# A change to a kernel

A Trainium2 kernel in Tile. Each change is traced through the code before it is run; then its result is given, and at the end why.

## The inputs

From the reference program:

~~~python
D_MODEL = 1024
BATCH = 1
SEQ = 1024
DEPTH = 1
GRID_W = 64
HEAD_DIM = 64
N_HEADS_DIL = 8
N_HEADS_NA = 8
WIDTH_DIL = N_HEADS_DIL * HEAD_DIM
WIDTH_NA = N_HEADS_NA * HEAD_DIM
DIL_PATTERNS = ((128, 1), (512, 4), (2048, 16))
QUERY_BLOCK = 64
NA_ROWS_MAX = 8
NA_COLS = 16
T5_BUCKETS = 32
T5_MAX_DISTANCE = 1024
D_FF = 2816
CONV_WIDTH = 3
RMS_EPS = 1e-6
IN_SPLITS = (WIDTH_DIL, WIDTH_DIL, WIDTH_DIL, WIDTH_NA, WIDTH_NA, WIDTH_NA, D_MODEL, D_MODEL)
IN_COLS = sum(IN_SPLITS)
kernel_name = "hybrid_dilated_neighbourhood_gated_encoder"
_drawn_inputs = setup_inputs
def setup_inputs(seed: int = 0) -> dict:
    key = jax.random.key(seed)
    ks = jax.random.split(key, 20)
    f32 = jnp.float32
    nrm = lambda k, shape, s: (jax.random.normal(k, shape, f32) * s)
    return {
        "x": nrm(ks[0], (BATCH, SEQ, D_MODEL), 1.0),
        "c": nrm(ks[1], (BATCH, D_MODEL), 1.0),
        "w_ada": nrm(ks[2], (DEPTH, D_MODEL, 6 * D_MODEL), D_MODEL ** -0.5),
        "b_ada": nrm(ks[3], (DEPTH, 6 * D_MODEL), 0.02),
        "g_mix": 1.0 + nrm(ks[4], (DEPTH, D_MODEL), 0.02),
        "w_in": nrm(ks[5], (DEPTH, D_MODEL, IN_COLS), D_MODEL ** -0.5),
        "rel_bias": nrm(ks[6], (T5_BUCKETS, N_HEADS_DIL), 0.5),
        "na_rpb": nrm(ks[7], (DEPTH, N_HEADS_NA, 2 * NA_ROWS_MAX - 1, 2 * NA_COLS - 1), 0.5),
        "w_branch_dil": nrm(ks[8], (DEPTH, WIDTH_DIL, D_MODEL), WIDTH_DIL ** -0.5),
        "w_branch_na": nrm(ks[9], (DEPTH, WIDTH_NA, D_MODEL), WIDTH_NA ** -0.5),
        "w_out": nrm(ks[10], (DEPTH, D_MODEL, D_MODEL), D_MODEL ** -0.5),
        "g_ffn": 1.0 + nrm(ks[11], (DEPTH, D_MODEL), 0.02),
        "w_up": nrm(ks[12], (DEPTH, D_MODEL, 2 * D_FF), D_MODEL ** -0.5),
        "conv_w": nrm(ks[13], (DEPTH, CONV_WIDTH, 2 * D_FF), CONV_WIDTH ** -0.5),
        "conv_b": nrm(ks[14], (DEPTH, 2 * D_FF), 0.01),
        "w_down": nrm(ks[15], (DEPTH, D_FF, D_MODEL), D_FF ** -0.5),
        "g_final": 1.0 + nrm(ks[16], (D_MODEL,), 0.02),
    }
def setup_inputs(seed=0):
    import zlib
    import numpy as np
    out = dict(_drawn_inputs(seed))
    spreads = {}
    factors = {'g_mix': 8.0, 'g_ffn': 4.053, 'conv_b': 21.502, 'g_final': 8.289}
    for name, (base, spread) in spreads.items():
        noise = np.random.default_rng([zlib.crc32(name.encode()), seed]).standard_normal(out[name].shape)
        drawn = base * np.exp(spread * noise) if base else spread * noise
        out[name] = __import__('jax').numpy.asarray(drawn.astype(out[name].dtype))
    for name, factor in factors.items():
        out[name] = (out[name] * factor).astype(out[name].dtype)
    return out
~~~

## The kernel

This version passes the check below. Parts that the changes do not touch are left out, as marked.

~~~python
import contextlib
import math
import itertools
import numpy as np
import concourse.bass as bass
from concourse import mybir
FT = mybir.dt.float32
FR = mybir.dt.float32r
AF = mybir.ActivationFunctionType
OP = mybir.AluOpType
PSUM = bass.MemoryType.PSUM
DRAM = bass.MemoryType.DRAM
S = 1024
D = 1024
KT = 8
FF = 22
EPS = 1e-6
NEG = -1e30
BIG = 3.0e38
G = 3
NA_T0 = (0, 2, 6, 10)
NA_NC = (6, 8, 8, 6)
def hybrid_encoder(tc, xT, c, w_ada, small, w_in, w_v, p1_bias, p23_bias, na_bias, ln2_mult, ident, w_br, w_out,
# ... lines 24 to 26 left out
    const = tc.alloc_tile_pool(name="const", bufs=1)
    wpool = tc.alloc_tile_pool(name="w", bufs=2)
    dram = tc.alloc_tile_pool(name="scr", bufs=1, space=DRAM)
    def f(ap):
        return ap.bitcast(FT)
    cpool = tc.alloc_tile_pool(name="consts", bufs=1, side="right")
    ada = cpool.tile([128, 120], FT, name="ada")[:, :48]
    cols = const.tile([128, 80], FT, name="cols")
    cs, ones, sig = cols[:, 0:8], cols[:, 8:9], cols[:, 16:24]
    am1, am2 = cols[:, 24:32], cols[:, 32:40]
    idt = const.tile([128, 128], FT, name="idt")
    sp.dma_start(idt, ident)
    sm = const.tile([128, 256], FT, name="sm")[:, :248]
# ... lines 40 to 43 left out
    def split(raw, hi, lo, lo_eng):
        act.activation(hi, raw, AF.Copy)
        lo_eng.tensor_tensor(lo, raw, f(hi), OP.subtract)
    def w_load(src):
        raw = wpool.tile([128, KT, 128], FT, name="wraw")
        sp.dma_start(raw, src)
        return raw
    def w_split(raw, lo_eng):
        hi = wpool.tile([128, KT, 128], FR, name="whi")
        lo = wpool.tile([128, KT, 128], FR, name="wlo")
        split(raw, hi, lo, lo_eng)
        return hi, lo
    def weights(src, lo_eng):
        return w_split(w_load(src), lo_eng)
    def product(psum, w, moving, k0=0, n=KT, ks=None):
        whi, wlo = w
        for k in ks or range(n):
            mhi, mlo = moving(k)
            pe.matmul(psum, whi[:, k0 + k], mhi, start=k == 0, stop=False)
            pe.matmul(psum, whi[:, k0 + k], mlo, start=False, stop=False)
            pe.matmul(psum, wlo[:, k0 + k], mhi, start=False, stop=k == n - 1)
    halves = [slice(0, 512), slice(512, 1024)]
    hpool = tc.alloc_tile_pool(name="h", bufs=1, side="right")
    h = {}
    def add_sums(pcol, sq, first, last, n=4):
        for t in range(n):
            pe.matmul(pcol[:, t:t + 1], sq[:, t * 128:(t + 1) * 128], ones, start=first and t == 0,
                      stop=last and t == n - 1, skip_group_check=True)
    def rstd_of(pcol, n):
        r = wpool.tile([128, 64], FT, name="rs", bufs=2)
        dve.tensor_scalar(r[:, :n], pcol[:, :n], 1.0 / D, EPS, OP.mult, OP.add)
        act.activation(r[:, :n], r[:, :n], AF.Sqrt)
        dve.reciprocal(r[:, :n], r[:, :n])
        return r
    def bcast(r, psum_pool, tag, n=4):
        pb = psum_pool.tile([128, 512], FT, name="pbc", tag=tag)
        for t in range(n):
            pe.transpose(pb[:, t * 128:(t + 1) * 128], r[:, t:t + 1].to_broadcast([128, 128]), idt)
        return pb
    def h_tile(dtype=FR):
        return hpool.tile([128, 512], dtype, name="h", bufs=32)
    xpool = tc.alloc_tile_pool(name="xs", bufs=4, side="right", reuse_waits="tile")
    def x_tile():
        return xpool.tile([128, S], FT, name="x")
    va_s = dram.tile([S, 512], FT, name="vas")
    va_b = dram.tile([9, 128, 512], FT, name="vab")
    vb_c = dram.tile([S, 512], FT, name="vbc")
    va_f = va_b.rearrange("j p n -> (j p) n")
    vb_s = [va_s[0:384], va_s[384:896], va_f[0:512], va_f[512:896]]
    g_scr = dram.tile([16, 128, S], FT, name="gs")
    o_scr = [dram.tile([4, 128, S], FT, name=n) for n in ("oa", "ob")]
    tpool = tc.alloc_tile_pool(name="tv", bufs=1, reuse_waits="tile")
    early = tc.alloc_tile_pool(name="early", bufs=1, reuse_waits="tile")
    ps = tc.alloc_tile_pool(name="ps0", bufs=1, space=PSUM, reuse_waits="tile")
    def t16(tag, dtype=FR):
        return tpool.tile([128, KT, 512], dtype, name=tag)
    def small_tile():
        return early.tile([128, 512], FT, name="mt", bufs=5)
    def bank(i):
        return ps.tile([128, 512], FT, name=f"b{i}")
    def ada_sums(parts, pa, start=True, stop=True):
        for i, (w, col) in enumerate(parts):
            n = w.shape[1] // 128
            for m in range(n):
                pe.matmul(pa[:, m:m + 1], w[:, m * 128:(m + 1) * 128], col, start=start and i + m == 0,
                          stop=stop and i == len(parts) - 1 and m == n - 1, skip_group_check=True)
        return pa
    def ada_rows(rows, n=KT):
        acc, out = (t[:, :rows[0].shape[1]] for t in (bank(6), small_tile()))
        last = min(n, KT - 1)
        for t in range(last + 1):
            dst = out if t == last else acc
            col = ones if t == n else cs[:, t:t + 1]
            if t == 0:
                dve.tensor_scalar(dst, rows[t], col, None, OP.mult)
            else:
                dve.scalar_tensor_tensor(dst, rows[t], col, acc, OP.mult, OP.add)
            yield out
    def ada_scaled(rows, n=0):
        for t in range(n, KT):
            act.activation(rows[t], rows[t], AF.Copy, scale=cs[:, t:t + 1])
            if t > n:
                pool.tensor_tensor(rows[n], rows[n], rows[t], OP.add)
            yield rows[n]
    def through(gen):
        for out in gen:
            pass
        return out
    def ada_load(j, tag):
        if tag:
            tile = t16(tag, FT)
            tiles = [tile[:, t:t + 2] for t in range(0, KT, 2)]
        else:
            tiles = [x_tile().rearrange("p (a b) -> p a b", a=2) for _ in range(4)]
        for i, t in enumerate(tiles):
            sp.dma_start(t, w_ada[j][:, 2 * i:2 * i + 2])
        return [t[:, i] for t in tiles for i in range(2)]
    def ada_halves():
        tile = t16("t0", FT).rearrange("p t n -> p (t n)")
        src = w_ada[0].rearrange("p t n -> p (t n)")
        for i in range(2):
            for t in range(2):
                cc = slice(2048 * i + 1024 * t, 2048 * i + 1024 * t + 1024)
                sp.dma_start(tile[:, cc], src[:, cc])
            yield [tile[:, 2048 * i + 256 * t:2048 * i + 256 * t + 256] for t in range(KT)]
    def ada_bias(j, pa):
        cc = slice(4 * j, 4 * j + 4)
        dve.tensor_tensor(ada[:, cc], pa[:, :4], b_ada[:, cc], OP.add)
    def ada_chunk(j, acc, b):
        ada_bias(j, ada_sums([(acc, ones)], bank(b)))
    def x_load(hf):
        x = []
        for kp in range(4):
            t = x_tile() if hf == 0 else wpool.tile([128, S], FT, name=("whi", "wlo")[kp % 2])
            sp.dma_start(t.rearrange("p (a b) -> p a b", a=2), xT[hf, kp])
            x += [t[:, 512 * i:512 * i + 512] for i in range(2)]
        return x
    def normed(x, k, pb):
        dve.tensor_tensor(x[k], x[k], pb, OP.mult)
    def modulated(x, hf, k):
        hi, lo = h[hf, k] = h_tile(), h_tile()
        t = bank(7)
        act.activation(t, x[k], AF.Identity, bias=ada[:, k:k + 1], scale=am1[:, k:k + 1])
        act.activation(hi, t, AF.Copy)
        return lambda: dve.tensor_tensor(lo, t, f(hi), OP.subtract)
    def warm(n):
        for _ in range(n):
            pe.matmul(idle, idt, idt, start=True, stop=True)
    def piece_bias(ks, pa):
        n = len(ks)
        ks = slice(ks[0], ks[-1] + 1)
        cc = [t[:, 0:16].rearrange("p (j k) -> p j k", j=2)[:, :, ks] for t in (ada, b_ada)]
        dve.tensor_tensor(cc[0], pa[:, :2 * n].rearrange("p (j i) -> p j i", j=2), cc[1], OP.add)
        dve.scalar_tensor_tensor(am1[:, ks], cc[0][:, 1], 1.0, g_mix[:, ks], OP.add, OP.mult)
    def raw_tile(br):
        return early.tile([128, 2, 512], FT, name="vraw", bufs=2) if br else \
            wpool.tile([128, 2, 512], FT, name="wraw")
    def v_load(br, kp):
        raw = raw_tile(br)
        sp.dma_start(raw, w_v[br, kp])
        return raw
    def v_split(raw, br, kp):
        for i in range(2):
            split(raw[:, i], vw[br][0][:, 2 * kp + i], vw[br][1][:, 2 * kp + i], pool)
    def v_products(br, hf, k, banks, ts=range(4)):
        hi, lo = vw[br]
        for t in ts:
            p = banks[t]
            hhi, hlo = (x[:, t * 128:t * 128 + 128] for x in h[hf, k])
            pe.matmul(p, hhi, hi[:, k], start=k == 0, stop=False, skip_group_check=True)
            pe.matmul(p, hlo, hi[:, k], start=False, stop=False, skip_group_check=True)
            pe.matmul(p, hhi, lo[:, k], start=False, stop=k == KT - 1, skip_group_check=True)
    def v_out(br, hf, banks):
        for t in list(banks)[::2]:
            vs = raw_tile(br)
            for i in range(2):
                act.activation(vs[:, i], banks[t + i], AF.Copy)
            r0 = hf * 512 + t * 128
            sp.dma_start((va_s, vb_c)[br][r0:r0 + 256].rearrange("(a p) n -> p a n", p=128), vs)
    def va_chunks(cc):
        v4 = va_s.rearrange("(r t) n -> r t n", r=4)[:, :, cc]
        for r in range(4):
            sp.dma_start(va_b[1:8, 32 * r:32 * r + 32, cc], v4[r, 16:240].rearrange("(j p) n -> j p n", p=32))
        for j, t0 in ((0, 0), (8, 240)):
            sp.dma_start(va_b[j, 0:64, cc].rearrange("(r p) n -> r p n", r=4), v4[:, t0:t0 + 16])
    act.activation(sig, cs, AF.Sigmoid)
    dve.tensor_tensor(cs, cs, sig, OP.mult)
    with tc.manual_schedule(engines={e.engine for e in (sp, act, dve, pool, pe)}):
        x = [x_load(0)]
        halves0 = ada_halves()
        pieces = [((0,), next(halves0))]
        sp.dma_start(sm, small)
        rows, raws = {}, [[v_load(br, 0) for br in range(2)]]
        pieces.append(((1,), next(halves0)))
        next(halves0, None)
        for j in range(1, 4):
            pieces.append(((2 * j, 2 * j + 1), ada_load(j, ("t0", "t1")[j % 2])))
# ... lines 221 to 242 left out
        for _ in range(3):
            next(summed)
        through(ada_scaled(pieces[0][1], 6))
        r = wpool.tile([128, 64], FT, name="rs", bufs=2)
        dve.tensor_scalar(r[:, :4], pcol[:, :4], 1.0 / D, EPS, OP.mult, OP.add)
        act.activation(r[:, :4], r[:, :4], AF.Sqrt)
        next(summed)
        dve.reciprocal(r[:, :4], r[:, :4])
        warm(2)
        pb = ps.tile([128, 512], FT, name="pbc", tag="b5")
        def broadcast():
            for t in range(4):
                pe.transpose(pb[:, t * 128:(t + 1) * 128], r[:, t:t + 1].to_broadcast([128, 128]), idt)
# ... lines 256 to 259 left out
        pbs = early.tile([128, 512], FT, name="pbs")
# ... lines 261 to 269 left out
        for p, (ks, _) in enumerate(pieces):
# ... lines 271 to 275 left out
            for k in ks:
                low = modulated(x[0], 0, k)
                for _ in range(2):
                    next(summed)
                low()
            if p == 0:
# ... lines 282 to 313 left out
        pb = ps.tile([128, 512], FT, name="pbc", tag="b2")
        scaled, summed = ada_scaled(rows[5]), ada_rows(rows[6])
        lows, qk_raw, ended = [], [], {}
        def second(k):
            if k < KT:
                normed(x[1], k, pb)
            if k > 1:
                lows.pop(0)()
                ended[6] = next(summed)
            if 0 < k <= KT:
                lows.append(modulated(x[1], 1, k - 1))
                ended[5] = next(scaled)
        broadcast()
        for k in range(KT):
# ... lines 328 to 372 left out
    qkpool = tc.alloc_tile_pool(name="qk", bufs=3, reuse_waits="tile")
    ps_g = tc.alloc_tile_pool(name="psg", bufs=2, space=PSUM, reuse_waits="tile")
    def qk_tiles(br, pr, ws=None):
        qt, kt = ((0, 4), (12, 16))[br]
        qs = [qkpool.tile([128, S], FR, name="qs") for _ in range(2)]
        ks = [qkpool.tile([128, S], FR, name="ks") for _ in range(2)]
        kl = [qkpool.tile([128, S], FR, name="kl") for _ in range(2)]
        qb = []
        def q_half(hf, w, p=None):
            cols = halves[hf]
            if p is None:
                p = ps_g.tile([128, 512], FT, name="pj")
# ... lines 385 to 388 left out
            for i in range(2):
# ... lines 390 to 394 left out
                act.activation(d[a], pp[a], AF.Copy)
                dve.tensor_tensor(d[b], pp[a], f(d[a]), OP.subtract)
        def q_windows(p, w, hf):
            whi, wlo = w
            for k in range(KT):
                mhi, mlo = (t.rearrange("p (r w c t) -> p r c w t", r=2, w=16, c=4) for t in h[hf, k])
                for x, (ww, m) in enumerate(((whi, mhi), (whi, mlo), (wlo, mhi))):
                    for r in range(2):
                        pe.matmul(p[:, 256 * r:256 * r + 256], ww[:, k], m[:, r], start=k + x + r == 0,
                                  stop=k == KT - 1 and x == 2, skip_group_check=True)
        def q_blocks():
            for i in range(2):
                q = qkpool.tile([128, S], FR, name="qb", bufs=2)
                for r in range(4):
                    pool.tensor_scalar(q.rearrange("p (b r j) -> p r b j", b=8, r=4)[:, r],
                                       f(qs[i][:, 256 * r:256 * r + 256]).rearrange("p (b j) -> p b j", b=8), 1.0, None,
                                       OP.mult)
                qb.append(q)
        def k_half(hf, w, p=None):
            cols = halves[hf]
            if p is None:
                p = ps_g.tile([128, 512], FT, name="pj")
                product(p, w, lambda k: h[hf, k])
            for i in range(2):
# ... lines 419 to 424 left out
                act.activation(kh[a], pp[a], AF.Copy, scale=0.125)
                dve.scalar_tensor_tensor(ll[a], pp[a], 0.125, f(kh[a]), OP.mult, OP.subtract)
        def k_copies():
            for i in range(2):
                a, b = slice(64 * i, 64 * i + 64), slice(64 - 64 * i, 128 - 64 * i)
                for t in (ks[i], kl[i]):
                    sp.dma_start(f(t[b]), f(t[a]))
# ... lines 432 to 448 left out
    def va_load(head, vr):
        cc = slice(64 * head, 64 * head + 64)
        sp.dma_start(vr[:, 0:8], va_s.rearrange("(t p) n -> p t n", p=128)[:, :, cc])
        sp.dma_start(vr[:, 8:15], va_b[1:8].rearrange("j p n -> p j n")[:, :, cc])
        for x_, j in ((0, 0), (64, 8)):
            sp.dma_start(vr[x_:x_ + 64, 15], va_b[j, 0:64, cc])
    def vb_load(head, vr):
        cc = slice(64 * head, 64 * head + 64)
        for cb in range(4):
            n = NA_NC[cb]
            sp.dma_start(vr[:16 * n, 4 * cb:4 * cb + 4], vb_s[cb].rearrange("(g p) n -> p g n", g=4)[:, :, cc])
    def v_tile(load, head, parts):
        vv = sm_pool.tile([128, 16, 128], FR, name="vv")
        lo = vv[:, :, 64:128]
        load(head, f(lo))
        for m, cs_ in parts:
            act.activation(vv[:m, cs_, 0:64], f(lo[:m, cs_]), AF.Copy)
            pool.tensor_tensor(lo[:m, cs_], f(lo[:m, cs_]), f(vv[:m, cs_, 0:64]), OP.subtract)
        return vv
    def vb_chunks(cc):
        for cb in range(4):
            t0, n = NA_T0[cb], NA_NC[cb]
            for r in range(4):
                sp.dma_start(vb_s[cb].rearrange("(w t r) n -> r w t n", r=4, t=n)[r, :, :, cc],
                             vb_c[256 * r:256 * r + 256, cc].rearrange("(w t) n -> w t n", t=16)[:, t0:t0 + n])
    ps_l = tc.alloc_tile_pool(name="psl", bufs=2, space=PSUM, reuse_waits="tile")
    ps_a = tc.alloc_tile_pool(name="psa", bufs=2, space=PSUM, reuse_waits="tile")
    sm_pool = tc.alloc_tile_pool(name="sm", bufs=2, reuse_waits="tile")
    lnm = sm_pool.tile([128, 384], FT, name="lnm", bufs=1)
    sp.dma_start(lnm, ln2_mult)
    def dil_inputs(head):
        bt = sm_pool.tile([128, 896], FT, name="bias", bufs=2)
        sp.dma_start(bt[:, 0:512], p1_bias[head])
        sp.dma_start(bt[:, 512:896], p23_bias[head])
        pool.tensor_tensor(bt[:, 512:896], bt[:, 512:896], lnm, OP.add)
        return bt, v_tile(va_load, head, ((128, slice(0, 16)),))
    early_inputs = [dil_inputs(head) for head in range(2)]
    qk = qk_tiles(0, 0, qk_w)
    def finish_o(po, dst):
        act.activation(dst, po[64:128], AF.Copy)
        dve.tensor_tensor(dst, po[0:64], dst, OP.add)
    def block_chunks(b):
        if b == 0:
            return (16, None), 256
        if b == 7:
            return (None, 208), 0
        return (32 * b - 16, 32 * b + 16), 128
    def attend_dil(pr, qk, work):
        qs, ks, kl, qb = qk
        u = [work.tile([128, S], FT, name=n) for n in ("u1", "u23")]
        st = sm_pool.tile([128, 2, 4, 8], FT, name="st")
        for i in range(2):
# ... lines 501 to 503 left out
            def window(t, t0, n=1):
                if t0 is None:
                    return t.rearrange("p (r x t) -> p x r t", r=4, x=16)[:, 0:16:15]
                return t.rearrange("p (r t) -> p r t", r=4)[:, :, t0:t0 + 32 * n].rearrange("p r (c t) -> p c r t", c=n)
            def softmax(d, bias, pp, mi, li):
                dve.tensor_tensor_reduce(pp, d, bias, -1.0, BIG, OP.add, OP.min, mi)
                act.activation(pp, pp, AF.Exp, bias=mi, scale=-1.0, accum_out=li)
            def split_t(pt):
                th, tl = work.tile([128, 512], FR, name="th", bufs=3), work.tile([128, 512], FR, name="tl", bufs=3)
                act.activation(th, pt, AF.Copy)
                dve.tensor_tensor(tl, pt, f(th), OP.subtract)
                return th, tl
            for r in range(4):
                s = ps_l.tile([128, 512], FT, name="S")
                P = sm_pool.tile([128, 2, 256], FT, name="P", bufs=5)
# ... lines 519 to 526 left out
                pt = ps_a.tile([128, 512], FT, name="T")
# ... lines 528 to 532 left out
                if r % 2 == 0:
                    po = ps_a.tile([128, 512], FT, name="O")
# ... lines 535 to 543 left out
            for n, bs in enumerate(((0, 7), (1, 2), (3, 4), (5, 6))):
                s = ps_l.tile([128, 512], FT, name="S")
                P = sm_pool.tile([128, 2, 256], FT, name="P", bufs=5)
# ... lines 547 to 558 left out
                for js in ([grp] if n < 3 else [(4, 5), (6, 7)]):
                    pt = ps_a.tile([128, 512], FT, name="T")
# ... lines 561 to 569 left out
                    for j in js:
# ... lines 571 to 573 left out
                        for part in parts:
                            z = part[0] // 4
                            fresh = po[z] is None
                            if fresh:
                                po[z] = ps_a.tile([128, 512], FT, name="O")
# ... lines 579 to 587 left out
        xs = work.tile([128, 2, 2, 8], FT, name="xs")
# ... lines 589 to 591 left out
        fa = work.tile([128, 2, 2, 8], FT, name="fa")
        fb = work.tile([128, 2, 2, 8], FT, name="fb")
        fl = work.tile([128, 2, 8], FT, name="fl")
        dve.tensor_tensor(fl, st[:, :, 0], xs[:, :, 0], OP.min)
        dve.tensor_tensor(fa[:, 0], fl, st[:, :, 0], OP.subtract)
        dve.tensor_tensor(fa[:, 1], fl, xs[:, :, 0], OP.subtract)
        act.activation(fa, fa, AF.Exp)
        dve.tensor_tensor(fb[:, 0], fa[:, 0], st[:, :, 1], OP.mult)
# ... lines 600 to 604 left out
        fx = work.tile([128, 2, 8], FT, name="fx")
# ... lines 606 to 608 left out
        for g, fac in ((0, fa[:, 0]), (1, fx)):
            for z in range(2):
                fw = sm_pool.tile([128, 4, 2, 64], FT, name="P", bufs=5)
                act.activation(fw, fac[:, :, 4 * z:4 * z + 4].rearrange("p i b -> p b i")
                               .rearrange("p b (i o) -> p b i o", o=1).to_broadcast([128, 4, 2, 64]), AF.Copy)
                pt = ps_a.tile([128, 512], FT, name="T")
# ... lines 615 to 623 left out
    def attend_na(pr, qk, work):
        qs, ks, kl, qb = qk
        oT = work.tile([128, S], FT, name="u1")
        for i in range(2):
# ... lines 628 to 630 left out
            st = work.tile([128, 2, 8], FT, name="stb")
# ... lines 632 to 634 left out
            for cb in range(4):
                t0, n = NA_T0[cb], NA_NC[cb]
                kn = 48 * n
                bt = sm_pool.tile([128, 896], FT, name="bias", bufs=2)
                sp.dma_start(bt[:, :2 * kn], na_bias[head][:, col:col + 2 * kn])
                P = sm_pool.tile([128, 2, 384], FT, name="P", bufs=5)
                for R in range(2):
                    s = ps_l.tile([128, 512], FT, name="S")
# ... lines 643 to 658 left out
            for pair in ((0, 3), (1, 2)):
# ... lines 660 to 663 left out
                for sp4 in spots:
                    pt = ps_a.tile([128, 512], FT, name="T")
                    for x_, (cb, g, R) in enumerate(sp4):
                        pe.transpose(pt[:m, 128 * x_:128 * x_ + 128], pn[cb][:, R, m * (g - R):m * (g - R) + m], idt)
                    th = work.tile([128, 512], FR, name="th", bufs=3)
                    tl = work.tile([128, 512], FR, name="tl", bufs=3)
                    act.activation(th[:m], pt[:m], AF.Copy)
                    dve.tensor_tensor(tl[:m], pt[:m], f(th[:m]), OP.subtract)
                    t3.append((th, tl))
                po = ps_a.tile([128, 512], FT, name="O")
                for y, cb in enumerate(pair):
                    jobs = ((1, t3[y], 128, 0, 256), (2, t3[2], 256 * y, 0, 256), (0, t3[y], 0, 0, 128),
                            (3, t3[y], 384, 128, 128))
                    for x_, (g, tt, c0, d0, n) in enumerate(jobs):
                        for t in tt:
                            pe.matmul(po[:, 256 * y + d0:256 * y + d0 + n], vv[:m, 4 * cb + g], t[:m, c0:c0 + n],
                                      start=x_ == 0 and t is tt[0], stop=x_ == 3 and t is tt[1],
                                      skip_group_check=True)
                for y, cb in enumerate(pair):
                    dst = oT[a].rearrange("p (r w t) -> p w r t", r=4, w=16)[:, :, :, 4 * cb:4 * cb + 4]
                    pv = po[:, 256 * y:256 * y + 256].rearrange("p (w r t) -> p w r t", w=16, r=4)
                    act.activation(dst, pv[64:128], AF.Copy)
                    dve.tensor_tensor(dst, pv[0:64], dst, OP.add)
        sp.dma_start(o_scr[1][pr], oT)
    def gate_tile(t):
        w = weights(w_in[24 + t], pool)
        for hf, cols in enumerate(halves):
            p = ps_g.tile([128, 512], FT, name="pj")
            product(p, w, lambda k: h[hf, k])
            g = gspool.tile([128, 512], FT, name="gs")
            act.activation(g, p, AF.Copy)
            sp.dma_start(g_scr[t][:, cols], g)
    gspool = tc.alloc_tile_pool(name="gs", bufs=2, side="right", reuse_waits="tile")
    with tc.tile_pool(name="at", bufs=2, reuse_waits="tile") as work:
        counts = (2, 2, 2, 2, 1, 1, 0, 6)
        for n in range(8):
            (attend_dil, attend_na)[n // 4](n % 4, qk, work)
            if n == 3:
                for hv in range(2):
                    vb_chunks(slice(hv * 256, hv * 256 + 256))
            if n < 7:
                qk = qk_tiles((n + 1) // 4, (n + 1) % 4)
                for t in range(sum(counts[:n]), sum(counts[:n + 1])):
                    gate_tile(t)
    for t in range(sum(counts[:7]), 16):
        gate_tile(t)
    sm_pool.release()
    ps_a.release()
    ps_l.release()
    qkpool.release()
    ps_g.release()
    gspool.release()
    hpool.release()
    ps = tc.alloc_tile_pool(name="ps", bufs=1, space=PSUM, reuse_waits="tile")
    mxpool = tc.alloc_tile_pool(name="mx", bufs=1, side="right", reuse_waits="tile")
    def half_tile(dtype=FT):
        return mxpool.tile([128, 512], dtype, name="x2", bufs=16)
    def load_x(src, hf, m):
        x = half_tile()
        sp.dma_start(x, src[m][:, halves[hf]])
        return x
    x2 = [[], []]
    mpool = tc.alloc_tile_pool(name="mg", bufs=1, side="right", reuse_waits="tile")
    ms = [mpool.tile([128, KT, S], FR, name=n) for n in ("mhi", "mlo")]
    def o_operands(br, tp):
        o = [tp.tile([128, 4, S], FR, name=f"o{br}{n}") for n in ("hi", "lo")]
        for hf in range(2):
            for pr in range(4):
                raw = opool.tile([128, 512], FT, name="oraw", bufs=4)
                sp.dma_start(raw, o_scr[br][pr][:, halves[hf]])
                split(raw, o[0][:, pr, halves[hf]], o[1][:, pr, halves[hf]], dve)
        return o
    opool = tc.alloc_tile_pool(name="o", bufs=1, reuse_waits="tile")
    o = [o_operands(0, opool)]
    sp_order = contextlib.ExitStack()
    with tc.tile_pool(name="gate", bufs=1, reuse_waits="tile") as work:
        sp_order.enter_context(tc.manual_schedule(engines={sp.engine}))
        w_raw = {m: w_load(w_br[m]) for m in range(2)}
        w_next = w_split(w_raw.pop(0), pool)
        o.append(o_operands(1, work))
        for m in range(KT):
            w = w_next
            w_raw[m + 2] = w_load(w_br[m + 2] if m + 2 < KT else w_out[m + 2 - KT])
            w_next = w_split(w_raw.pop(m + 1), pool)
            for hf in range(2):
                sg = []
                for br in range(2):
                    g = work.tile([128, 512], FT, name="g", bufs=8)
                    sp.dma_start(g, g_scr[8 * br + m][:, halves[hf]])
                    act.activation(g, g, AF.Sigmoid)
                    p = ps.tile([128, 512], FT, name="pj", bufs=6)
                    product(p, w, lambda k: [t[:, k, halves[hf]] for t in o[br]], 4 * br, 4)
                    dve.tensor_tensor(g, p, g, OP.mult)
                    sg.append(g)
                dve.tensor_tensor(sg[0], sg[0], sg[1], OP.add)
                split(sg[0], ms[0][:, m, halves[hf]], ms[1][:, m, halves[hf]], dve)
                x2[hf].append(half_tile())
                sp.dma_start(x2[hf][-1], xT[hf, m // 2][:, m % 2])
        sp_order.close()
    out_raw = [w_raw.pop(KT + 1)]
    opool.release()
    def operand(t, hi, lo, lo_eng):
        act.activation(hi, t, AF.Copy)
        lo_eng.tensor_tensor(lo, t, f(hi), OP.subtract)
    STEPS = (("11", "B11"), ("S2", "T2"), ("S1", "T1"), ("S3", "T3"), ("12", "B21"), ("S4", "B22"), ("22", "T4"))
    names = tuple(b for _, b in STEPS)
    def a_operands(raw, n, work, st, lo_eng=pool, last=False, ws=None, held=False):
        a11, a12, a21, a22 = raw[0][:, 0], raw[0][:, 1], raw[1][:, 0], raw[1][:, 1]
        ws = big([128, 2, n, 128]) if ws is None else ws
        S2, S1 = ws[:, 0], ws[:, 1]
        def pair(src, names, hi, lo, eng=pool):
            split(src, hi, lo, eng)
            for i, name in enumerate(names):
                st[name] = (hi[:, i], lo[:, i])
        def sums():
            pool.tensor_tensor(S1, a21, a22, OP.add)
            pool.tensor_tensor(S2, S1, a11, OP.subtract)
            pool.tensor_tensor(a21, a11, a21, OP.subtract)
        if not held:
            sums()
        hi, lo = (wpool.tile([128, KT, 128], FR, name=t).rearrange("p (a b) m -> p a b m", a=2)[:, :, :n]
                  for t in ("whi", "wlo"))
        pair(raw[0], ("11", "12"), hi, lo, lo_eng)
        yield
        if held:
            sums()
            yield
        hi, lo = (work(t).tile([128, 2, n, 128], FR, name=t, bufs=3) for t in ("wsh", "wsl"))
        pair(ws, ("S2", "S1"), hi, lo)
        if not held:
            dve.tensor_tensor(a12, a12, S2, OP.subtract)
        yield
        hi, lo = (work(t).tile([128, 2, n, 128], FR, name=t, bufs=3) for t in ("wsh", "wsl"))
        pair(raw[1], ("S3", "22"), hi, lo)
        yield
        if held:
            dve.tensor_tensor(a12, a12, S2, OP.subtract)
        s4 = work("wsl").tile([128, 2, n, 128], FR, name="wsl", bufs=3) if last else big([128, 2, n, 128], FR)
        pair(raw[0][:, 1:2], ("S4",), s4[:, 0:1], s4[:, 1:2])
        yield
    def products(st, n, moving, done, seq=range(7), in_psum=False):
        p, c = {}, {}
        def bank(x_):
            p[x_] = ps.tile([128, 512], FT, name="pj", bufs=6)
            return p[x_]
        def tmp(x_):
            c[x_] = wide()
            return c[x_]
        for j in seq:
            a, b = STEPS[j]
            x_ = "abcdacd"[j]
            psum = bank(x_) if j < 4 else p[x_]
            whi, wlo = st[a]
            for k in range(n):
                bhi, blo = moving(b, k)
                pe.matmul(psum, whi[:, k], bhi, start=j < 4 and k == 0, stop=False, skip_group_check=True)
                pe.matmul(psum, whi[:, k], blo, start=False, stop=False, skip_group_check=True)
                pe.matmul(psum, wlo[:, k], bhi, start=False, stop=k == n - 1, skip_group_check=True)
                if k == 1:
                    yield -1
            if j == 0:
                act.activation(tmp("t"), psum, AF.Copy)
            elif j == 1:
                dve.tensor_tensor(c["t"], psum, c["t"], OP.add)
            elif j == 2:
                dve.tensor_tensor(tmp("v"), psum, c["t"], OP.add)
            elif j == 3:
                dst = p["b"] if in_psum else c["v"]
                dve.tensor_tensor(dst, psum, c["v"], OP.add)
                done(1, 1, dst)
            elif j == 4:
                done(0, 0, psum)
            elif j == 5:
                dve.tensor_tensor(psum, psum, c["t"], OP.add)
                done(0, 1, psum)
            else:
                dst = psum if in_psum else c["t"]
                dve.tensor_tensor(dst, psum, c["t"], OP.add)
                done(1, 0, dst)
            yield j
    def reserve(tile_pool, tags):
        for name, size, bufs in tags:
            tile_pool.tile([128, size // 4], FT, name=name, bufs=bufs)
    keep = tc.alloc_tile_pool(name="keep", bufs=1, reuse_waits="tile")
    reserve(keep, (("wc", 2048, 5), ("big", 4096, 9)))
    def wide(dtype=FT):
        return keep.tile([128, 512], dtype, name="wc", bufs=5)
    def big(shape, dtype=FT):
        return keep.tile(shape, dtype, name="big", bufs=9)
    movs = {g0: {} for g0 in range(0, 9, G)}
    rest = (9, 10, 20, 21)
    stages = itertools.cycle(("pcol", "pbc"))
    def moved(n, k, src, then=None):
        if n in dops:
            hi, lo = (t[:, k] for t in dops[n])
        else:
            hi, lo = (work1[n].tile([128, 512], FR, name=n + e, bufs=G) for e in "hl")
        copy = ps.tile([128, 512], FT, name="stage", tag=next(stages))
        act.activation(copy, src, AF.Copy)
        act.activation(hi, src, AF.Copy)
        dve.tensor_tensor(lo, copy, f(hi), OP.subtract)
        if then:
            then(copy)
        return hi, lo
    def a_load(i):
        ra = big([128, S])
        sp.dma_start(ra, a_scr[i])
        return ra
    def b_operands(g0, mov):
        ra = [[a_load(i + 11 * j) for j in range(2)] for i in range(g0, g0 + G)]
        b = [(r[0][:, :512], r[0][:, 512:], r[1][:, :512], r[1][:, 512:]) for r in ra]
        yield
        t1 = [wide() for _ in range(G)]
        for k in range(G):
            b11, t2, b21, b22 = b[k]
            pool.tensor_tensor(t1[k], t2, b11, OP.subtract)
            pool.tensor_tensor(t2, b22, t1[k], OP.subtract)
        yield
        for n, src in (("B11", 0), ("T2", 1), ("T1", None), ("T3", 0), ("B21", 2), ("B22", 3), ("T4", 2)):
            if n in mov:
                continue
            mov[n] = []
            for k in range(G):
                b11, t2, b21, b22 = b[k]
                def then(copy):
                    if n == "T2":
                        dve.tensor_tensor(b11, copy, b11, OP.subtract)
                    if n == "B21":
                        dve.tensor_tensor(b21, copy, t2, OP.subtract)
                mov[n].append(moved(n, k, t1[k] if n == "T1" else b[k][src], then))
            yield
    def early_operand(k):
        lo = f(dops["B11"][1][:, k])
        sp.dma_start(lo, a_scr[k][:, :512])
        movs[0].setdefault("B11", []).append(moved("B11", k, lo))
    def end_operands(ends):
        ra = [a_load(i) for i in rest]
        yield
        yield
        spots = [(hf, i) for hf in range(2) for i in range(4)]
        for j in range(7):
            for x_, (hf, i) in enumerate(spots):
                if x_ // G == j:
                    ends[hf, i] = moved(names[j], x_ % G, ra[i][:, halves[hf]])
            yield
    def acc(m, hf, src):
        xx = x3[m, hf]
        dve.scalar_tensor_tensor(xx, src, ada[:, 40 + m:41 + m], xx, OP.mult, OP.add)
    jobs = [(g0, q) for g0 in range(0, 9, G) for q in range(4)]
    def down_load(g0, q):
        raw = []
        for i in range(2):
            r = wpool.tile([128, KT, 128], FT, name="wraw").rearrange("p (a b) m -> p a b m", a=2)[:, :, :G]
            sp.dma_start(r, w_down[q + 4 * i].rearrange("p (a b) m -> p a b m", a=2)[:, :, g0:g0 + G])
            raw.append(r)
        return raw
    oppools = [tc.alloc_tile_pool(name=n, bufs=1, reuse_waits="tile") for n in ("B11", "B21")]
    ops = {n: [p.tile([128, 4, 512], FR, name=n + e) for e in ("hi", "lo")] for n, p in zip(("B11", "B21"), oppools)}
    x_scr = dram.tile([KT, 128, S], FT, name="xs")
    a_scr = dram.tile([FF, 128, S], FT, name="as")
    shift2 = ada[:, 24:32]
    dshift = am1[:, :4]
    dve.tensor_tensor(dshift, shift2[:, 4:], shift2[:, :4], OP.subtract)
    def shifted(src, b, hi, lo):
        act.activation(hi, src, AF.Identity, bias=b)
        dve.scalar_tensor_tensor(lo, src, b, f(hi), OP.add, OP.subtract)
    def out_tile(hf, m, sqa, scaled):
        cols = halves[hf]
# ... lines 932 to 934 left out
        p = ps.tile([128, 512], FT, name="pj", bufs=6)
# ... lines 936 to 949 left out
    def up_load(t):
        raw = []
        for i in range(2):
            r = big([128, KT, 128]) if t in (0,) or t > 1 and t % 2 else wpool.tile([128, KT, 128], FT, name="wraw")
            sp.dma_start(r, w_up[up_order[t] + FF * i])
            raw.append(r.rearrange("p (a b) m -> p a b m", a=2))
        return raw
# ... lines 957 to 962 left out
    pcol = ps.tile([128, 512], FT, name="pcol")
    add_sums(pcol, sqa, True, False)
    add_sums(pcol, sq, False, True)
    bc = bcast(rstd_of(pcol, 4), ps, "pbc")
    for k in range(KT):
        dve.tensor_tensor(m1[k], m1[k], bc, OP.mult)
        hi, lo = ops[("B11", "B21")[k // 4]]
        shifted(m1[k], shift2[:, k:k + 1], hi[:, k % 4], lo[:, k % 4])
    m2 = []
    sqa = wide()
    for m in range(KT - 1):
        m2.append(half_tile())
        out_tile(1, m, sqa, m2[m])
        if m == 3:
            raw = {0: up_load(0)}
        if m > 3:
            pool.tensor_tensor(m2[m - 4], m2[m], m2[m - 4], OP.subtract)
    sts = [{} for _ in range(FF)]
    raw[1] = up_load(1)
    prep = [a_operands(raw.pop(t), 4, lambda t: work, sts[t], (dve, pool)[t], held=True) for t in range(2)]
    next(prep[0])
    next(prep[0])
    next(prep[1])
    late_mm, late_others = contextlib.ExitStack(), contextlib.ExitStack()
    late_mm.enter_context(tc.manual_schedule(engines={pe.engine}))
    late_others.enter_context(tc.manual_schedule(engines={act.engine, dve.engine, pool.engine}))
    m2.append(half_tile())
    sq = out_tile(1, KT - 1, sqa, m2[KT - 1])
    mpool.release()
    oppool2 = tc.alloc_tile_pool(name="ops2", bufs=1, side="right", reuse_waits="tile")
    for n in ("T2", "T1", "T3"):
        ops[n] = [oppool2.tile([128, 4, 512], FR, name=n + e) for e in ("hi", "lo")]
    oppool3 = tc.alloc_tile_pool(name="ops3", bufs=1, side="right", reuse_waits="tile")
    dops = {n: ops[n] for n in ("T2", "T1", "T3")}
    dops["B11"] = [oppool3.tile([128, G, 512], FR, name="B11" + e) for e in "hl"]
    first_ws = oppool3.tile([128, 2, G, 128], FT, name="ws")
    late = {n: [] for n in ("B22", "T4")}
    with tc.tile_pool(name="up", bufs=2, reuse_waits="tile") as work:
        def conv_in(y, t, hf, src):
            act.activation(y[:, halves[hf]], src, AF.Identity, bias=conv[:, 3, t:t + 1], scale=conv[:, 1, t:t + 1])
        def conv_taps(y, t, ph):
            w0, w2 = conv[:, 0, t:t + 1], conv[:, 2, t:t + 1]
            def tap(dst, src, wt):
                dve.scalar_tensor_tensor(y[:, dst], src, wt, y[:, dst], OP.mult, OP.add)
            tap(slice(256, 768), ph[0], w0)
            tap(slice(768, 1024), ph[1][:, 0:256], w0)
            tap(slice(1, 256), ph[1][:, 256:511], w0)
            tap(slice(0, 256), ph[0][:, 256:512], w2)
            tap(slice(256, 768), ph[1], w2)
            tap(slice(768, 1023), ph[0][:, 1:256], w2)
        def up_products(t, st, seq=range(7)):
            u, ys = [{}, {}], {i: big([128, S]) for i in range(2) if t == FF - 1}
            def done(i, hf, src):
                u[i][hf] = src
                if len(u[i]) == 1 and t < 2:
                    return
                with tc.high_priority(offset=-300 if t == FF - 1 else 0):
                    finish(i, hf)
            def finish(i, hf):
                if i not in ys:
                    ys[i] = big([128, S])
                for n in range(2) if t < 2 else (hf,):
                    conv_in(ys[i], up_order[t] + FF * i, n, u[i][n])
                if len(u[i]) == 2:
                    conv_taps(ys[i], up_order[t] + FF * i, u[i])
                if len(u[0]) + len(u[1]) == 4:
                    act.activation(ys[1], ys[1], AF.Gelu_apprx_tanh)
                    dve.tensor_tensor(ys[0], ys[0], ys[1], OP.mult)
                    sp.dma_start(a_scr[up_order[t]], ys[0])
            return products(st, 4, lambda n, k: late[n][k] if n in late else (ops[n][0][:, k], ops[n][1][:, k]), done,
                            seq, t > 1)
        gens = [up_products(t, sts[t], (0, 4, 1, 2, 3, 5, 6)) for t in range(2)]
        def advance(g):
            for j in g:
                if j >= 0:
                    return j
        t2 = {}
        def staged(k):
            return ps.tile([128, 512], FT, name="stage", tag="pcol") if k == 1 else \
                ps.tile([128, 512], FT, name="pj", bufs=6)
        def copied(k):
            t2[k] = staged(k)
            act.activation(t2[k], m1[k], AF.Copy)
        def t2_sum(k):
            dve.tensor_tensor(m2[k], m2[k], bc, OP.mult)
            dve.tensor_tensor(t2[k], t2[k], m2[k], OP.add)
            act.activation(ops["T2"][0][:, k], t2[k], AF.Identity, bias=shift2[:, 4 + k:5 + k])
            act.activation(m1[k], t2[k], AF.Copy)
        def t2_low(k):
            dve.scalar_tensor_tensor(ops["T2"][1][:, k], t2[k], shift2[:, 4 + k:5 + k], f(ops["T2"][0][:, k]), OP.add,
                                     OP.subtract)
        def t1_sum(k):
            dve.tensor_tensor(m2[4 + k], m2[4 + k], bc, OP.mult)
            dve.tensor_tensor(t2[k], m2[4 + k], t2[k], OP.subtract)
            act.activation(ops["T1"][0][:, k], t2[k], AF.Copy)
        def t1_low(k):
            dve.tensor_tensor(ops["T1"][1][:, k], t2[k], f(ops["T1"][0][:, k]), OP.subtract)
        copied(0)
        next(prep[0])
        pool.tensor_tensor(m2[3], m2[7], m2[3], OP.subtract)
        pcol = ps.tile([128, 512], FT, name="pcol")
        add_sums(pcol, sqa, True, False)
        next(gens[0])
        add_sums(pcol, sq, False, True)
        r = rstd_of(pcol, 4)
        copied(1)
        advance(gens[0])
        bc = bcast(r, ps, "pbc")
        copied(2)
        t2_sum(0)
        next(prep[1])
        next(prep[1])
        advance(gens[1])
        t2_sum(1)
        t2_low(0)
        advance(gens[0])
        t2_sum(2)
        t2_low(1)
        advance(gens[1])
        t1_sum(0)
        t2_low(2)
        t1_low(0)
        copied(3)
        t2_sum(3)
        next(prep[0])
        t1_sum(1)
        t2_low(3)
        t1_low(1)
        t1_sum(2)
        t1_sum(3)
        t1_low(2)
        t1_low(3)
        for k in range(4):
            pool.tensor_tensor(m1[4 + k], m1[4 + k], m1[k], OP.subtract)
        for k in range(4):
            shifted(m2[k], dshift[:, k:k + 1], ops["T3"][0][:, k], ops["T3"][1][:, k])
        next(prep[0])
        for k in range(4):
            late["B22"].append((half_tile(FR), half_tile(FR)))
            shifted(m2[4 + k], shift2[:, 4 + k:5 + k], *late["B22"][k])
        for k in range(4):
            late["T4"].append((half_tile(FR), half_tile(FR)))
            operand(m1[4 + k], *late["T4"][k], pool)
        next(prep[1])
        next(prep[1])
        late_others.close()
        for _ in range(3):
            for g in gens:
                advance(g)
        late_mm.close()
        for t in range(FF):
            nxt = iter(())
            if t + 2 < FF:
                raw[t + 2] = up_load(t + 2)
            if 0 < t < FF - 1:
                nxt = a_operands(raw.pop(t + 1), 4, lambda t: work, sts[t + 1], last=t + 2 == FF)
                next(nxt)
            for j in gens[t] if t < 2 else up_products(t, sts[t]):
                for _ in range((0, 0, 0, 0, 0, 2, 1)[j] if t == 1 else j in (1, 2, 5)):
                    next(nxt, None)
                if t == FF - 2 and j == 4:
                    early_operand(0)
                if t == FF - 2 and j == 6:
                    early_operand(1)
                if t == FF - 1 and j == 0:
                    early_operand(2)
                    more = b_operands(0, movs[0])
                    next(more)
                    next(more)
                if t == FF - 1 and j in (1, 2, 3):
                    next(more)
    for p in oppools[::-1]:
        p.release()
    x3 = {}
    def x3_load(q):
        for m, hf in ((q + 4, 1), (q, 0), (q, 1), (q + 4, 0)):
            x3[m, hf] = load_x(x_scr, hf, m)
    work1 = {n: tc.alloc_tile_pool(name=n, bufs=1, reuse_waits="tile") for n in ("wsh", "wsl", "B21", "B22", "T4")}
    for n in ("wsh", "wsl"):
        reserve(work1[n], ((n, 3072, 3),))
    for n in ("B21", "B22", "T4"):
        reserve(work1[n], [(n + e, 2048, G) for e in "hl"])
    ends = {}
    sts = [{} for _ in jobs]
    first = a_operands(down_load(*jobs[0]), G, work1.get, sts[0], ws=first_ws)
    sp_order = contextlib.ExitStack()
    sp_order.enter_context(tc.manual_schedule(engines={sp.engine}))
    x3_load(0)
    for _ in range(4):
        with tc.high_priority(offset=500):
            next(first)
        next(more, None)
    for n, (g0, q) in enumerate(jobs):
        nxt = iter(())
        if n + 1 < len(jobs):
            nxt = a_operands(down_load(*jobs[n + 1]), G, work1.get, sts[n + 1])
        if n < 3:
            x3_load(n + 1)
        if n == 2:
            sp_order.close()
        if q == 2:
            more = b_operands(g0 + G, movs[g0 + G]) if g0 + G < 9 else end_operands(ends)
        for j in products(sts[n], G, lambda b, k: movs[g0][b][k], lambda i, hf, src: acc(q + 4 * i, hf, src),
                          in_psum=True):
            if j in (0, 1, 2, 5):
                next(nxt, None)
            if q == 2 and j in (0, 3) or q == 3 and j >= 0:
                next(more)
    def end_weights(m):
        raw = wpool.tile([128, KT, 128], FT, name="wraw")
        sp.dma_start(raw[:, :4].rearrange("p (a b) m -> p a b m", a=2),
                     w_down[m].rearrange("p (a b) m -> p a b m", a=2)[:, :, 9:11])
        w = big([128, 2, 4, 128], FR)
        split(raw[:, :4], w[:, 0], w[:, 1], dve)
        return w[:, 0], w[:, 1]
    def end_norm(hf, cs, bc, m):
        xx = x3[m, hf][:, cs]
        dve.scalar_tensor_tensor(xx, xx, g_fin[:, m:m + 1], bc, OP.mult, OP.mult)
        sp.dma_start(out[m][:, halves[hf]][:, cs], xx)
    end_w = {m: end_weights(m) for m in range(2)}
    before = None
    with tc.manual_schedule(engines={dve.engine}):
        for hf, cs in ((0, slice(0, 512)), (1, slice(0, 256)), (1, slice(256, 512))):
            n = cs.stop - cs.start
            late = []
            for m in range(KT):
                if hf == 0 and m + 2 < KT:
                    end_w[m + 2] = end_weights(m + 2)
                p = ps.tile([128, 512], FT, name="pj", bufs=6)[:, :n]
                product(p, end_w[m], lambda i: [t[:, cs] for t in ends[hf, i]], n=4)
                xx = x3[m, hf][:, cs]
                dve.scalar_tensor_tensor(xx, p, ada[:, 40 + m:41 + m], xx, OP.mult, OP.add)
                if before and m >= 1:
                    end_norm(*before, m - 1)
                sq = wide()[:, :n]
                act.activation(sq, xx, AF.Square)
                if m == 0:
                    sqa = sq
                elif m < 6:
                    pool.tensor_tensor(sqa, sqa, sq, OP.add)
                else:
                    late.append(sq)
            if before:
                for m in range(KT - 1, KT):
                    end_norm(*before, m)
            pcol = ps.tile([128, 512], FT, name="pcol")
            late.insert(0, sqa)
            for i, sq in enumerate(late):
                add_sums(pcol, sq, i == 0, i == len(late) - 1, n // 128)
            before = hf, cs, bcast(rstd_of(pcol, n // 128), ps, "pbc", n // 128)[:, :n]
        hf, cs, bc = before
        y = {m: wide().rearrange("p (t s) -> p t s", t=2) for m in range(0, KT, 2)}
        for m in range(KT):
            yy, xx = y[m // 2 * 2][:, m % 2], x3[m, hf][:, cs]
            if m < 8:
                dve.scalar_tensor_tensor(yy, xx, g_fin[:, m:m + 1], bc, OP.mult, OP.mult)
            else:
                act.activation(xx, xx, AF.Copy, scale=g_fin[:, m:m + 1])
                pool.tensor_tensor(yy, xx, bc, OP.mult)
        for m in (0,2,4,6):
            (act if m == 2 else sp).dma_start(out[m:m + 2, :, halves[hf]][:, :, cs].rearrange("t p s -> p t s"), y[m])
    for p in (oppool3, oppool2, mxpool, *list(work1.values())[::-1], keep, ps, dram, wpool, cpool, const):
        p.release()
_POS = np.array([4 * t + r for r in range(4) for t in range(256)])
def _bucket(rel):
    n, exact = 16, 8
    a = np.abs(rel)
    af = np.maximum(a, 1).astype(np.float32)
    large = exact + (np.log(af / np.float32(exact)) / np.float32(math.log(1024 / exact))
                     * np.float32(n - exact)).astype(np.int32)
    large = np.minimum(large, n - 1)
    return np.where(rel > 0, n, 0) + np.where(a < exact, a, large)
def _p1_index():
    p = np.arange(128)[:, None]
    def window(u0, u1):
        r, u = np.divmod(np.arange(4 * (u1 - u0)), u1 - u0)
        rel = 4 * (u0 + u - 16 - p % 32) + r - p // 32
        return np.where(np.abs(rel) <= 64, _bucket(rel), 32)
    none = np.full((128, 64), 32)
    return np.concatenate([none, window(32, 48), window(0, 32), window(32, 64), window(16, 32), none], axis=1)
def _p23_index():
    p, u = np.arange(128)[:, None], np.arange(384)[None, :]
    dt = u - 128 - p
    near, far = np.abs(dt) <= 64, dt % 4 == 0
    return np.where(near | far, _bucket(4 * dt), 32), np.where(near & far, math.log(2.0), 0.0).astype(np.float32)
# ... lines 1248 to 1261 left out
def _rows(w):
    k, n = w.shape[0] // 128, w.shape[1] // 128
    return w.reshape(k, 128, n, 128).transpose(2, 1, 0, 3)
def _cols(v):
    return v.reshape(-1, 128).T
# ... lines 1267 to 1295 left out
def kernel(**inputs):
# ... lines 1297 to 1302 left out
    args = {k: nc.dram_tensor(k, v.shape, mybir.dt.from_np(v.dtype), kind="ExternalInput").ap()
            for k, v in arrays.items()}
    out = nc.dram_tensor("out", (KT, 128, S), FT, kind="ExternalOutput").ap()
# ... lines 1306 to 1313 left out
~~~

## The check

Each version is built for the chip and then run in the instruction-level simulator with its race detector on. The run must end, and the outputs must be finite and agree with the reference within bounds. A version can fail by a data race, a semaphore race, a deadlock, NaN or inf, wrong values, a read of memory that it has not written, or a refusal by the build. The simulator fills memory that was never written with NaN and refuses most reads of bytes that still belong to an earlier tile. Tile gives a tile its slot at its first write; tiles of one tag take their slots in the order in which the code first writes them, while other ready work may be reordered; a deadlock over slots is found when the kernel is built.

## Change 1, to the kernel above

~~~diff
--- before.py
+++ after.py
@@ -797,7 +797,8 @@
         pair(raw[1], ("S3", "22"), hi, lo)
         yield
         if held:
-            dve.tensor_tensor(a12, a12, S2, OP.subtract)
+            pool.tensor_tensor(a12, a12, S2, OP.subtract)
+            yield
         s4 = work("wsl").tile([128, 2, n, 128], FR, name="wsl", bufs=3) if last else big([128, 2, n, 128], FR)
         pair(raw[0][:, 1:2], ("S4",), s4[:, 0:1], s4[:, 1:2])
         yield
@@ -1094,17 +1095,17 @@
         t1_low(3)
         for k in range(4):
             pool.tensor_tensor(m1[4 + k], m1[4 + k], m1[k], OP.subtract)
+        next(prep[0])
         for k in range(4):
             shifted(m2[k], dshift[:, k:k + 1], ops["T3"][0][:, k], ops["T3"][1][:, k])
-        next(prep[0])
+        for p in (1, 1, 0, 1):
+            next(prep[p])
         for k in range(4):
             late["B22"].append((half_tile(FR), half_tile(FR)))
             shifted(m2[4 + k], shift2[:, 4 + k:5 + k], *late["B22"][k])
         for k in range(4):
             late["T4"].append((half_tile(FR), half_tile(FR)))
             operand(m1[4 + k], *late["T4"][k], pool)
-        next(prep[1])
-        next(prep[1])
         late_others.close()
         for _ in range(3):
             for g in gens:
~~~

### Trace

1. The diff, in order.
   - Hunk 1, `a_operands`, `held` branch: `a12 -= S2` moves from DVE to Pool, and a `yield` follows it. It touches `raw[0][:, 1]` and `ws[:, 0]`.
   - Hunk 2, late section: `next(prep[0])` moves ahead of the T3 loop, and `for p in (1, 1, 0, 1)` follows that loop. The two trailing `next(prep[1])` go. Tags concerned are `wsh`/`wsl` (3 buffers), `big` (9), `x2` (16) and `pj` (6).

2. Generator counts. A held generator now yields after: (1) the 11/12 split, (2) `sums()`, (3) the S2/S1 split, (4) the S3/22 split, (5) the Pool subtract, (6) the S4 split. prep[0] takes two early calls, one after `copied(0)`, one after `t2_sum(3)`, one before T3 and one in the loop: 6. prep[1] takes one, then two, then three in the loop: 6. Each stops at its sixth yield, so there is no StopIteration, and `st["S4"]` is set for both before `late_others.close()`. S4 is first used at j=5, drawn in the later `for t in range(FF)` loop. Held-false callers keep four yields.

3. Is the Pool operation legal and on the right data? `a12` and `S2` are fp32 in SBUF: for t=0 `raw` is a `big` tile, for t=1 `wraw`, and `ws` is `big`. The Trainium skill bars GpSimd from PSUM, and none is used. Shapes are both [128, 4, 128]. The old a12 is read by the step (1) split, traced earlier, and `S2` comes from `sums()` in step (2). The S4 activation reads a12 afterwards. The write crosses from Pool to ACT, and Tile tracks that read-after-write. The next Pool subtract for the S4 low part also reads a12, lane for lane, in the same partitions. The values are the same as before.

4. Does the fourth `wsh` tile now block something it waits for? First writes: prep[0] S2/S1 (#1), prep[1] S2/S1 (#2), prep[0] S3/22 (#3), prep[1] S3/22 (#4). With 3 buffers, #4 waits for #1, whose readers are the gens[0] matmuls at j=1 (S2) and j=2 (S1). In the ACT manual order #4 now stands ahead of B22 and T4 instead of behind them. PE order after the close is j1 g0, j1 g1, j2 g0. These need T2 and T1 only (`STEPS[1]`, `STEPS[2]`), whose writes `t2_sum`..`t1_low(3)` precede the new loop on ACT and DVE. B22 is needed at j=5 and T4 at j=6.

5. Do those matmuls need PSUM banks that later work frees? `pj` holds t2[0], a0, t2[2], a1, t2[3] (t2[1] is on `pcol`), which is five. b0 takes the sixth. b1, c0 and c1 need t2[0], t2[2] and t2[3] free, and their last readers are `t1_low(0)`, `(2)` and `(3)`, all before T3 on DVE. So j2 g0 runs without any evacuation of b0, and slot #1 is released. The same readers govern `wsl`. d0 at j=3 needs an evacuation, but nothing in the reordered section waits on j=3.

6. Pool order is now: four m1 subtracts, a12 of prep[0], S3/22 low of prep[1], a12 of prep[1], S4 low of 0, S4 low of 1, then four T4 lows. Only the S3/22 split of prep[1] waits on PE, and by step 5 that wait is met.

7. `x2` slots: m1 and m2 fill 16. B22 takes 8 tiles. m1[0..3] are freed by the Pool subtracts and m2[0..3] by T3, eight in all, both ahead. T4's first four tiles take m2[4..7] after B22; for k=2, m1[4] and m1[5] are free after their operands. No S4 step holds an `x2` tile, so this closes.

8. `big` order: s4 of prep[0] still precedes s4 of prep[1], and the y tiles come after the close, as before. raw0 (2), ws0, ws1 and two s4 are six of the tag's tiles. Some of `out_tile` is left out, but its tiles precede this region in the same order. `wraw` of t=1 is freed by prep[1]'s last split, whose inputs are all available, so `up_load(2)` can proceed.

9. T3 itself: `shifted` reads m2[k] and `dshift`; the moved prep[0] call writes only a12. DVE loses two subtracts, and neither fed another DVE instruction: S4's low part is on Pool.

10. Weighing: no fault found. The riskiest new access is ACT's write of the fourth `wsh` tile ahead of B22 and T4. It is closed by PE's j=1 and j=2 needing only T2, T1 and the banks freed by the `t1_low` calls. The forecast is that the version passes.

Verdict before the run: it passes the check (chance of passing: 92 in 100).

### Result

The version passed the check. It also gave the right result on a Trainium2 chip.

## Why change 1 passed

A near version deadlocked:

~~~text
DeadlockException: Deadlock detected!
Tile wraw_8697 (needed by I-8698, InstDMACopy from kernel.py::955) is waiting for a slot of tag 'wraw' (without tag= or offset=, a tile's tag is its name) of pool 'w' (bufs=2); all of that tag's slots are held by wraw_8350, wraw_8352.
Tile wsh_8540 (needed by I-8542, InstActivation from kernel.py::45) is waiting for a slot of tag 'wsh' (without tag= or offset=, a tile's tag is its name) of pool 'up' (bufs=3); all of that tag's slots are held by wsh_8423, wsh_8472, wsh_8536.
If the tiles on a line above must be live at the same time, raise bufs= for their tag or give some of them another tag.
[cut]
~~~

From that version to this one:

~~~diff
--- before.py
+++ after.py
@@ -1087,5 +1087,4 @@
         t2_sum(3)
         next(prep[0])
-        next(prep[1])
         t1_sum(1)
         t2_low(3)
@@ -1097,10 +1096,9 @@
         for k in range(4):
             pool.tensor_tensor(m1[4 + k], m1[4 + k], m1[k], OP.subtract)
-        for p in prep:
-            next(p)
+        next(prep[0])
         for k in range(4):
             shifted(m2[k], dshift[:, k:k + 1], ops["T3"][0][:, k], ops["T3"][1][:, k])
-        for p in prep:
-            next(p)
+        for p in (1, 1, 0, 1):
+            next(prep[p])
         for k in range(4):
             late["B22"].append((half_tile(FR), half_tile(FR)))
~~~

The weak place is the fourth `wsh` tile, written by `pair(raw[1], ("S3", "22"), hi, lo)` of `prep[1]` on a tag with `bufs=3`. It needs the first tile's slot. That tile holds S2 and S1 of `prep[0]`, read by `gens[0]` at j=1 and j=2, and j=2 multiplies by T1.

Here the ACT order is fixed by `manual_schedule`. The passing version makes this call in `for p in (1, 1, 0, 1)`, after every `t1_sum` and `t1_low`, so T1 can be complete before ACT reaches the blocked write.

The near version calls `next(prep[1])` straight after the third `wsh` tile, before `t1_sum(1)`. ACT then waits for a slot that only the j=2 matmuls free. Those wait for T1 parts that ACT writes later, in `t1_sum(1)` to `t1_sum(3)`. The message shows this: `wsh_8540`, needed by an InstActivation in `split`, waits on three held tiles. The `wraw` line is likely its consequence: the raw tiles of `prep[1]` are not yet released, so `up_load(2)` waits.

The slot rule comes from the message and the stated Tile behaviour; the order comes from the code. The build stopped, so the near version never reached a chip.

The trace in hindsight. The forecast was right. Step 4 decided it: it found the fourth tile waiting on j=1 and j=2, and showed T2 and T1 written ahead. Step 5 properly closed the banks: five `pj` tiles, b0 sixth, the rest freed by `t1_low`. The six yields and six calls per generator recount correctly.

Step 7 does not hold as written. Its "m1 and m2 fill 16" rests on the left-out allocation of `m1`, and its tally stops at k=2. On that premise k=3 would find only `m1[6]` free for two tiles, because `m1[7]` is still to be read, so "this closes" does not follow from it. The pass shows that the slots suffice, so the premise is likely wrong; the printed code does not show how. No printed line makes another step false. Step 8 also partly rests on left-out `out_tile`, as it said.

To carry over. When a generator step that writes a rotating tag is moved within a manually ordered engine stream, find which matmuls free the slot it needs, and check that every operand part those matmuls read from that engine is written earlier in its stream, and that the parts other engines write (here the low halves, on DVE and Pool) do not wait for the moved step.
